# A change to a kernel

A Trainium2 kernel in raw Bass. Each change is traced through the code before it is run; then its result is given, and at the end why.

## The inputs

From the reference program:

~~~python
D_MODEL = 1024
BATCH = 1
SEQ = 256
DEPTH = 2
HEAD_DIM = 64
N_A_LAYERS = DEPTH // 2
N_B_LAYERS = DEPTH - N_A_LAYERS
DIFF_HEADS = D_MODEL // (2 * HEAD_DIM)
DIL_GROUPS = ((128, 1), (512, 4), (2048, 16))
N_GROUPS = len(DIL_GROUPS)
DIL_HEADS = D_MODEL // HEAD_DIM
D_FF = 4 * D_MODEL
ROPE_THETA = 10000.0
BLOCK = 128
LAM_STD = 0.1
EPS = 1e-6
MEM_LEN = 256
CONV_WIDTH = 256
CONV_K = 3
RET_HEADS = 4
RET_QK_DIM = 64
RET_V_DIM = 128
RET_CHUNK = 128
RET_QK = RET_HEADS * RET_QK_DIM
RET_V = RET_HEADS * RET_V_DIM
ROPE_BASE = 10000.0
SG_GROUPS = 4
SG_GROUP_DIM = 64
SG_WIDTH = SG_GROUPS * SG_GROUP_DIM
SG_CHUNK = 128
N_BRANCH = 3
XA_HEADS = 4
XA_HEAD_DIM = D_MODEL // XA_HEADS
D_FF_2 = -(-8 * D_MODEL // (3 * 256)) * 256
IN_WIDTHS = (CONV_WIDTH, CONV_WIDTH, CONV_WIDTH,
             RET_QK, RET_QK, RET_V, RET_V,
             2 * SG_WIDTH,
             N_BRANCH * D_MODEL)
IN_COLS = int(sum(IN_WIDTHS))
_drawn_inputs = setup_inputs
def setup_inputs(seed=0):
    out = dict(first_inputs(seed))
    for name, value in second_inputs(seed + 1).items():
        if name != "x":
            out[name + "_2"] = value
    return out
def setup_inputs(seed=0):
    import zlib
    import numpy as np
    out = dict(_drawn_inputs(seed))
    spreads = {}
    factors = {'a_k_gain': 3.268,
     'a_lam_q1': 8.0,
     'a_sub_gain': 2.84,
     'kv_norm': 8.0,
     'kv_k_gain': 8.0,
     'b_norm': 8.0,
     'b_q_gain': 8.0,
     'norm_mix_2': 3.604,
     'ret_gn_2': 8.0,
     'sg_ln_2': 8.0,
     'norm_xa_2': 8.0,
     'norm_mem_2': 8.0,
     'norm_ffn_2': 5.353,
     'final_norm_2': 2.854}
    for name, (base, spread) in spreads.items():
        noise = np.random.default_rng([zlib.crc32(name.encode()), seed]).standard_normal(out[name].shape)
        drawn = base * np.exp(spread * noise) if base else spread * noise
        out[name] = __import__('jax').numpy.asarray(drawn.astype(out[name].dtype))
    for name, factor in factors.items():
        out[name] = (out[name] * factor).astype(out[name].dtype)
    return out
~~~

## The kernel

This version passes the check below. Parts that the changes do not touch are left out, as marked.

~~~python
import math
from contextlib import ExitStack
import numpy as np
import concourse.bass as bass
from concourse import mybir
from concourse.alu_op_type import AluOpType as ALU
ACT = mybir.ActivationFunctionType
F32, F32R, BF16, I32 = mybir.dt.float32, mybir.dt.float32r, mybir.dt.bfloat16, mybir.dt.int32
X = mybir.AxisListType.X
P = 128
EPS = 1e-6
RAW, SPLIT = 3, 3
AHEAD = SPLIT - 1
TILE = 2048
# ... lines 15 to 28 left out
    def mark(self, name, key=None, by=1):
        s = self.sem(name)
        self.count[name] += by
        if key is not None:
            assert key not in self.seen, key
            self.seen[key] = (name, self.count[name])
        return s, by
    def at(self, *key):
        if self.known is None:
            self.asked.add(key)
            return self.sem("unknown"), 1
        name, value = self.known[key]
        return self.sem(name), value
# ... lines 42 to 61 left out
def build(nc, a, a_c, out, known):
    S, D = a["x"].shape[1:]
    T = S // P
# ... lines 65 to 70 left out
    with ctx:
        M = Marks(nc, ctx, known)
        mark, at = M.mark, M.at
# ... lines 74 to 80 left out
        whi = sb("whi", [P, SPLIT, TILE], F32R)
        wlo = sb("wlo", [P, SPLIT, TILE], F32R)
# ... lines 83 to 85 left out
        hT = [(h_both[:, :, 0, :], h_both[:, :, 1, :]), (sb("hT1_hi", [P, KD, S], F32R), sb("hT1_lo", [P, KD, S], F32R))]
# ... lines 87 to 93 left out
        st = sb("st", [P, 64])
        nw = sb("nw", [P, 4, 16])
        rst = sb("rst", [P, 8])
        rsp = sb("rsp", [P, T])
        msp = sb("msp", [P, 2, T])
        rqk = sb("rqk", [P, 2, T, 8])
        mx = sb("mx", [P, 8])
        power = sb("power", [P, 1])
# ... lines 102 to 113 left out
        ps = ctx.enter_context(nc.psum_tensor("ps", [P, 8, 512], F32))
        ACC, TB, SC, OB = 0, 2, 4, 6
        DN = [[SC, SC + 1], [OB, OB + 1]]
        ACCB = [[ACC], [ACC + 1]]
        SCB = [[SC], [SC + 1]]
        UP_FIRST, UP_LATER = (ACC, ACC + 1, OB, OB + 1), (TB, TB + 1, ACC, ACC + 1)
# ... lines 120 to 163 left out
        for half in range(2):
# ... lines 165 to 196 left out
        qkT = [take(4, S) for _ in range(2)]
# ... lines 198 to 251 left out
        gfin = kmf[:, 0:D]
        fin = vm
# ... lines 254 to 278 left out
        def settle(eng, ins, name, *key, by=1):
            ins.then_inc(*mark(name, key, by))
            eng.wait_ge(*at(*key))
# ... lines 282 to 293 left out
        A_UNITS, A_MEM, A_OUT = 12, 20, 24
        A_ROTATIONS = {2: (0, 0), 4: (0, 1), 8: (1, 0), 11: (1, 1)}
        MEM_TURNS, O_TURNS = {8: 0, 9: 1}, (A_FROM[0] + 12, A_MEM + 1)
        turned_at = {}
# ... lines 298 to 317 left out
        def _(sp):
# ... lines 319 to 321 left out
            for m, (kc, cols, srcs) in enumerate(tiles):
                slot = m % RAW
                if m >= RAW:
                    sp.wait_ge(*at("lo", m - RAW))
                view = raw[:, slot, :].rearrange("p (k n) -> p k n", k=kc)
                if m < 2:
                    for t in range(T):
                        last = sp.dma_start(x[:, t, m * 512:(m + 1) * 512], a["x"][0, t * P:(t + 1) * P, m * 512:(m + 1) * 512])
                        last.then_inc(*mark(f"x_loaded{m}", ("xload", m) if t == T - 1 else None, 16))
# ... lines 331 to 351 left out
            for t in range(T):
                for n in range(2):
                    cols = slice(n * 512, (n + 1) * 512)
                    sp.wait_ge(*at("final", t, n))
                    sp.dma_start(out[0, t * P:(t + 1) * P, cols], fin[:, t, cols]).then_inc(*mark("stored", ("stored", t, n), 16))
            sp.wait_ge(*at("stored", T - 1, 1))
        @block.tensor
        def _(pe):
# ... lines 360 to 377 left out
            def tile(h, k0, banks, start, stop, turned=None, free=None, mid=None, early=None, by_block=False, event="T free"):
                m = c.m
                kc, cols, _ = tiles[m]
                hi, lo = h
                if m not in PARTS:
                    pe.wait_ge(*at("lo", m))
                n = min(512, cols)
                halves = range(cols // n)
                for outer in range(T) if by_block else halves:
                    for inner in halves if by_block else range(T):
# ... lines 388 to 393 stand in the diff
                            if m in PARTS and t == 0 and k % (kc // PARTS[m]) == 0:
                                pe.wait_ge(*at(*part("lo", m, k * PARTS[m] // kc)))
                            w = k * cols + half * n
                            acc = ps[:, banks[t][half], 0:n]
                            wh, wl = whi[:, m % SPLIT, w:w + n], wlo[:, m % SPLIT, w:w + n]
                            xh, xl = hi[:, k0 + k, t * P:(t + 1) * P], lo[:, k0 + k, t * P:(t + 1) * P]
                            pe.matmul(acc, xh, wh, start=start and k == 0, stop=False)
                            pe.matmul(acc, xh, wl, start=False, stop=False)
                            ins = pe.matmul(acc, xl, wh, start=False, stop=stop and k == kc - 1)
                            if k == kc - 1:
                                ins.then_inc(*mark("products", ("acc", m, t, half)))
                            if m == 0 and t == 0 and k == 0:
                                x_half(0, 1)
                            if early is not None and t == half == 0 and k == kc - 1:
                                early()
                            if mid is not None and (half, t, k) == ((0, T - 1, kc // 2 - 1) if cols == n else (1, 0, kc - 1)):
                                mid()
                c.m += 1
            def chunk(h, turned=None, k0=0, k1=KD, hooks=(None, None), early=None, late=None):
                ch = c.ch
                free = (lambda t, half: ("acc free", ch - 1, t)) if ch else None
                for mid, first in zip(hooks, (early, late)):
                    if k0 < k1:
                        kc = tiles[c.m][0]
                        tile(h, k0, ACCB, k0 == 0, k0 + kc == KD, turned, free if k0 == 0 else None, mid, first)
                        k0 += kc
                if k0 == KD:
# ... lines 421 to 429 left out
            def unit_turn(i, s):
                for g in range(2):
                    pe.wait_ge(*at("rope", i, s))
                    transposes([qk_raw[s][:, t, k * P:(k + 1) * P] for k in (2 * g, 2 * g + 1) for t in range(T)])
                return c.tu
            def scores(i, p):
# ... lines 436 to 439 left out
                pe.wait_ge(*at("T free", uq[i] + p // 2))
                pe.wait_ge(*at("T free", uk[i] + p // 2))
                for t in range(T):
                    a0, b0 = SEGS[t]
                    for h in range(2):
                        r = slice(64 * h, 64 * h + 64)
                        pe.matmul(ps[:, SC + h, a0:b0], qkT[0][r, p, t * P:(t + 1) * P],
                                  qkT[1][r, p, 0:b0 - a0], start=t == 0, stop=False)
# ... lines 448 to 454 left out
            def av(i, p):
# ... lines 456 to 461 left out
                col = slice(p * P, (p + 1) * P)
                pe.matmul(ps[:, OB, col], prT[p % 2][:, 0, 0:P], v[:, 0, col], start=True, stop=True)
                pe.matmul(ps[:, OB + 1, col], prT[p % 2][:, 0, P:2 * P], v[:, 0, col], start=True, stop=False)
                ins = pe.matmul(ps[:, OB + 1, col], prT[p % 2][:, 0, 2 * P:3 * P], v[:, 1, col], start=False, stop=True)
                ins.then_inc(*mark("weighted", ("av", i, p)))
            uq, uk, up = {}, {}, {}
# ... lines 468 to 477 stand in the diff
                        scores(i, s - 2)
                    if 4 <= s <= 7:
                        up[(i, s - 4)] = turned_at["p", i, s - 4] = c.tu
                        turn_p(i, s - 4)
                    if 5 <= s <= 8:
                        av(i, s - 5)
                if n in MEM_TURNS:
                    half = MEM_TURNS[n]
                    turned_at["mem", half] = c.tu
# ... lines 487 to 492 stand in the diff
            bt, bu = {}, {}
            def b_turn(half, g, s):
                i = NA + G3 * half + g
                bt[half, g, s] = turned_at["b", half, g, s] = c.tu
                unit_turn(i, s)
            def b_scores(half, i):
# ... lines 499 to 510 left out
                mine = slice(t * P, (t + 1) * P)
                for g, keys, col in ((0, slice(0, S), slice(0, S)), (1, mine, slice(S, S + P)), (2, mine, slice(S + P, S + 2 * P))):
                    for h in range(2):
                        r = slice(64 * h, 64 * h + 64)
# ... lines 515 to 550 left out
            def up_chunk(turned=None, early=None, slot=None, n=0, mid=None, h=hT[0]):
                ch = c.ch
                hi, lo = h
                for k0 in (0, 4):
                    m = c.m
                    pe.wait_ge(*at("lo", m))
                    for nb in range(4):
                        if k0 == 0 and nb % 2 == 0:
                            pe.wait_ge(*at("acc free", ch - 1, nb // 2))
                        for k in range(4):
                            if turned is not None and nb == 0 and k % 2 == 0:
                                pe.wait_ge(*at("T free", turned + (k0 + k) // 2))
                            w = k * 512 + nb * P
                            acc = ps[:, ACC + nb // 2, (nb % 2) * S:(nb % 2 + 1) * S]
                            wh, wl = whi[:, m % SPLIT, w:w + P], wlo[:, m % SPLIT, w:w + P]
                            xh, xl = hi[:, k0 + k, :], lo[:, k0 + k, :]
                            pe.matmul(acc, wh, xh, start=k0 == k == nb % 2 == 0, stop=False)
                            pe.matmul(acc, wh, xl, start=False, stop=False)
                            ins = pe.matmul(acc, wl, xh, start=False, stop=k0 == 4 and k == 3 and nb % 2 == 1)
                        if nb % 2:
                            ins.then_inc(*mark("products", ("acc", m, nb // 2, 0)))
                        if early is not None and k0 == 0 and nb == 1:
                            early()
                        if mid is not None and nb == 1:
                            mid(n + k0 // 4)
                    c.m += 1
                    if k0 == 4:
                        c.ch += 1
                    if slot is not None:
                        slot(n + k0 // 4)
            def up_apart(banks, turned=None, early=None, second=False):
                ch = c.ch
                hi = hT[0][0]
                for k0 in (0, 4):
                    m = c.m
                    pe.wait_ge(*at("lo", m))
                    for nb in range(4):
                        if k0 == 0 and (nb % 2 == 0 or early is not None and nb < 2) and not (second and nb == 0):
                            pe.wait_ge(*at("acc free", ch - 1, nb if early is not None and nb < 2 else nb // 2))
                        for k in range(4):
                            if turned is not None and nb == 0 and k % 2 == 0:
                                pe.wait_ge(*at("T free", turned + (k0 + k) // 2))
# ... lines 593 to 595 left out
                        for k in range(4):
                            w = k * 512 + nb * P
                            ins = pe.matmul(ps[:, banks[nb], 0:S], wlo[:, m % SPLIT, w:w + P], hi[:, k0 + k, :], start=False,
                                            stop=k0 == 4 and k == 3)
                        if nb % 2:
                            ins.then_inc(*mark("products", ("acc", m, nb // 2, 0)))
                        if early is not None and k0 == 0 and nb == 1:
# ... lines 603 to 605 left out
            def mlp(v):
                G = FF // 512
                up_apart(UP_FIRST, tx[v], lambda: x_half(v, 1))
                for j in range(1, G + 1):
                    if j < G:
                        up_apart(UP_LATER, second=j == 1)
                    for i in range(2):
                        last = j == G and i == 1
                        pe.wait_ge(*at("up lo", v, j - 1, i))
                        tile(hT[1], 4 * ((j - 1) % 2) + 2 * i, DN, j == 1 and i == 0, last, None, None,
                             (lambda: x_half(v + 1, 0)) if last else None)
# ... lines 617 to 623 left out
            for n in range(A_UNITS):
                ch = c.ch
                free = (lambda t, half: ("acc free", ch - 1, t)) if ch and n % 2 == 0 else None
                tile(hT[0], 4 * (n % 2), ACCB, n % 2 == 0, n % 2 == 1, tx[0] if n < 6 else None, free)
                c.ch += n % 2
                a_slot(n)
            for n in range(2):
                if n == 0:
# ... lines 632 to 638 stand in the diff
                tile(hT[1], 4 * (n % 2), ACCB, n % 2 == 0, n % 2 == 1, None, free)
                c.ch += n % 2
                a_slot(n)
            ch = c.ch
            tile(hT[0], 0, ACCB, True, False, turned_at["o", 0], lambda t, half: ("acc free", ch - 1, t))
            a_slot(A_MEM)
            pe.wait_ge(*at("exp", NA - 1, 3))
            tile(hT[0], 0, SCB, True, False, None, None, None, lambda: o_turn(1))
            a_slot(A_MEM + 1)
# ... lines 648 to 652 left out
            for n in range(B_PRODUCTS):
# ... lines 654 to 663 left out
                if n == 1:
                    for t in range(T):
                        pe.wait_ge(*at("sumsq", 2, t))
# ... lines 667 to 697 left out
            for l in range(L2):
# ... lines 699 to 797 left out
                def xa_values(h):
                    pe.wait_ge(*at("T free", up_[h]))
                    if h >= 2:
                        pe.wait_ge(*at("xo lo", l, h - 2))
# ... lines 802 to 831 left out
                for h in range(2):
                    pe.wait_ge(*at("xo lo", l, h))
# ... lines 834 to 859 left out
        def _(act):
# ... lines 861 to 863 left out
            def split(m):
# ... lines 865 to 867 left out
                if m >= SPLIT:
                    act.wait_ge(*at("acc", m - SPLIT, T - 1, tiles[m - SPLIT][1] // 1024))
                sc.activation(whi[:, m % SPLIT, :], raw[:, m % RAW, :], CP).then_inc(*mark("hi_ready", ("hi", m)))
            def split_part(m, j):
                act.wait_ge(*at(*part_landed(m, j)))
                cols = part_of(m, j)
                sc.activation(whi[:, m, cols], raw[:, m, cols], CP).then_inc(*mark("hi_ready", part("hi", m, j)))
# ... lines 875 to 898 left out
            def kv_hi(n):
                for k in range(4 * n, 4 * n + 4):
                    u = turned_at["b x"] + k // 2
                    act.wait_ge(*at("b in", u))
                    ins = sc.activation(by_position(hT[1][0][:, k, :]), by_token(ps[:, bank_of(u), k % 2 * S:(k % 2 + 1) * S]), CP,
                                        scale=gcol("kv", k))
                    if k % 2:
                        ins.then_inc(*mark("hi_turned", ("kv hi", u)))
            def plain(dst, n=512):
                u = c.tu
                act.wait_ge(*at("T", u))
                b = ps[:, TB + u % 2, 0:n]
                if len(dst.shape) == 3:
                    b = b.rearrange("p (k s) -> p k s", k=dst.shape[1])
                sc.activation(dst, b, CP).then_inc(*mark("turned_a", ("T free", u)))
                c.tu += 1
            def skip(n=1):
                c.tu += n
            def stats(v, junk):
                for t in range(T):
                    for n in range(2):
                        act.wait_ge(*at(*x_ready(v, t, n)))
                    if t:
                        act.wait_ge(*at("sumsq", v, t - 1))
                    sc.activation(junk, x[:, t, :], ACT.Square, accum_out=st[:, t:t + 1]).then_inc(
# ... lines 924 to 930 left out
            def out_of_acc(fn, dst, rs=None, n=512, ts=range(T)):
# ... lines 932 to 934 left out
                for t in ts:
                    act.wait_ge(*at("acc", m, t, 0))
                    scale = 1.0 if rs is None else rs[0][:, t:t + 1]
# ... lines 938 to 968 left out
            def b_hook(hook):
# ... lines 970 to 985 left out
                if hook in B_MEM_TURNS:
# ... lines 987 to 989 left out
                    for k in range(4 * B_MEM_TURNS[hook], 4 * B_MEM_TURNS[hook] + 4):
                        sc.activation(hT[0][0][:, k, :], mem2[:, k, :], CP, scale=gcol("mem1", k)).then_inc(
                            *mark("memory_hi", ("mem 2 hi", k)))
            def b_products(n):
                if n < B_PRODUCTS:
# ... lines 995 to 1004 left out
                    for tt in range(T):
                        act.wait_ge(*at("acc free", c.ch - 1, tt))
                        act.wait_ge(*(at("sq read", i, 0) if s else at("sq read", i - 1, 1)))
                        sc.activation(sq[:, tt, :], qk_raw[s][:, tt, :], ACT.Square).then_inc(
                            *mark("squares", ("sq", i, s, tt)))
                elif n < B_PRODUCTS + 4:
# ... lines 1011 to 1013 left out
                    for b in range(2):
                        act.wait_ge(*at("acc", MB + n, b, 0))
                        sc.activation(k2s[k][:, b, :], ps[:, ACC + b, :], CP).then_inc(*mark("acc_out_a", ("acc free", c.ch, b)))
# ... lines 1017 to 1032 left out
            def mlp(v, l):
                G = FF // 512
                for j in range(G + 1):
                    if j < G:
# ... lines 1037 to 1042 left out
                        for b in range(2):
# ... lines 1044 to 1046 left out
                            first = (UP_LATER if j else UP_FIRST)[2 * b]
                            sc.activation(up_c[:, b, :].rearrange("p (k s) -> p k s", k=2), ps[:, first:first + 2, S:2 * S], CP).then_inc(
# ... lines 1049 to 1065 left out
            split_part(0, 0)
            turn(2, hT[0], lambda k: gcol("a_norm", 2 + k), 2)
            for j in range(1, PARTS[0]):
                split_part(0, j)
            x_half(0, 1)
# ... lines 1071 to 1083 stand in the diff
                if n in MEM_TURNS:
                    half = MEM_TURNS[n]
                    c.tu = turned_at["mem", half]
                    for k in range(4 * half, 4 * half + 4, 2):
                        u = c.tu
# ... lines 1089 to 1095 left out
            def a_products(n):
                if n < A_UNITS:
# ... lines 1098 to 1108 left out
                    for tt in range(T):
# ... lines 1110 to 1114 left out
                        sc.activation(sq[:, tt, :], qk_raw[s][:, tt, :], ACT.Square).then_inc(
                            *mark("squares", ("sq", i, s, tt)))
                elif n < A_UNITS + 4:
                    k = 4 * ((n - A_UNITS) // 2)
                    for b in range(2):
                        act.wait_ge(*at("acc", n, b, 0))
                        sc.activation(kms[:, k + 2 * b:k + 2 * b + 2, :].rearrange("p k s -> p (k s)"), ps[:, ACC + b, :], CP).then_inc(
# ... lines 1122 to 1124 left out
                else:
                    k = (n - A_UNITS - 4) // 2
# ... lines 1127 to 1130 left out
            def a_squares(i):
# ... lines 1132 to 1138 left out
                for t in range(T):
# ... lines 1140 to 1142 left out
                    sc.activation(sq[:, t, :], src, ACT.Square).then_inc(*mark("squares", ("o sq", i, t)))
            for n in range(A_OUT):
                for i in range(NA):
                    if 0 <= n - A_FROM[i] - 3 < 4:
                        exps(i, n - A_FROM[i] - 3)
                    if n == A_FROM[i] + 9:
                        a_squares(i)
                if n == 1:
                    c.m += 1
# ... lines 1152 to 1157 stand in the diff
                        *mark("masks", ("masks",)))
                if n % 2 and 1 < n < A_MEM:
                    a_products(n)
                if n == 5:
                    act.wait_ge(*at("lam dots"))
                    sc.activation(lamt[:, 2:4], lamt[:, 0:2], ACT.Exp).then_inc(*mark("lam_exps", ("lam exps",)))
                a_turned(n)
                if n == 2:
                    act.wait_ge(*at("mem"))
                    for t in range(T):
                        if t:
                            act.wait_ge(*at("sumsq m", 0, t - 1))
                        sc.activation(wide[:, T * D:T * D + D], memr[:, t, :], ACT.Square, accum_out=st[:, 4 + t:5 + t]).then_inc(
                            *mark("sumsq", ("sumsq m", 0, t)))
                if n == 5:
                    act.wait_ge(*at("rs mem", 0))
                    for t in range(T):
                        act.wait_ge(*at("sumsq m", 0, t))
                        ins = sc.activation(memr[:, t, :], memr[:, t, :], CP, scale=rst[:, 4 + t:5 + t])
# ... lines 1177 to 1204 left out
            junk2 = pnf[:, 4608:5632]
            for l in range(L2):
# ... lines 1207 to 1235 left out
                for gi in range(6):
# ... lines 1237 to 1255 left out
                    if gi == 3:
                        for t in range(T):
                            act.wait_ge(*at("ret centred", l, t))
                            sc.activation(rop[:, t, :], on[:, t, :], ACT.Square).then_inc(
# ... lines 1260 to 1277 left out
                def xq_hi(h):
                    act.wait_ge(*at("acc", c.m - 1, h % 2, 0))
                    sc.activation(q_hi[:, 2 * h:2 * h + 2, :].rearrange("p k s -> p (k s)"), ps[:, ACC + h % 2, :], CP).then_inc(
                        *mark("q_hi", ("q hi", l, h)))
                def xexps(h):
# ... lines 1283 to 1285 left out
                    for t in range(T):
                        ins = sc.activation(px[h % 2][:, t, :], ps[:, SC + h % 2, t * S:(t + 1) * S], ACT.Exp, scale=rst[:, 4 + t:5 + t],
                                            bias=mx[:, 4 + t:5 + t] if h % 2 else mx[:, 2 + t:3 + t],
                                            accum_out=st[:, 8 + 2 * h + t:9 + 2 * h + t])
# ... lines 1290 to 1327 left out
                for j in range(NG + 1):
                    if j < NG:
                        if j:
                            tick()
                        else:
                            begin(v + 2, junk2)
                        tick()
                        m = c.m - 1
                        for b in range(2):
# ... lines 1337 to 1339 left out
                            first = (UP_LATER if j else UP_FIRST)[2 * b]
                            sc.activation(f_low[b], ps[:, first:first + 2, S:2 * S], CP).then_inc(*mark("low_products", ("ff low", l, j, b)))
                        if j == 0:
                            act.wait_ge(*at("r turned", l))
                            sc.activation(r_row, ps[:, SC, 0:S], CP).then_inc(*mark("row_scales_turned", ("r row", l)))
# ... lines 1345 to 1348 left out
                        sc.activation(hT[1][0][:, k:k + 2, :], f_u, CP).then_inc(*mark("ff_hi", ("ff hi", l, j)))
                        c.ch += 1
                    if j:
                        tick()
                x_half(v + 3, 0)
# ... lines 1354 to 1364 stand in the diff
                part_ = fin[:, 0, n * 512:(n + 1) * 512]
                sc.activation(part_, part_, CP, scale=rsp[:, 0:1]).then_inc(*mark("final_ready_a", ("final", 0, n)))
            act.wait_ge(*at("root", 1))
            act.wait_ge(*at("gained", 1, 1))
            sc.activation(fin[:, 1, 512:1024], fin[:, 1, 512:1024], CP, scale=rsp[:, 1:2]).then_inc(
# ... lines 1370 to 1372 left out
        def _(dve):
            c = Walk()
            vec = nc.vector
            def split(m):
# ... lines 1377 to 1380 left out
                vec.tensor_tensor(wlo[:, m % SPLIT, :], raw[:, m % RAW, :], whi[:, m % SPLIT, :], ALU.subtract).then_inc(
                    *mark("lo_ready", ("lo", m)))
            def split_part(m, j):
                dve.wait_ge(*at(*part_landed(m, j)))
                dve.wait_ge(*at(*part("hi", m, j)))
                cols = part_of(m, j)
                vec.tensor_tensor(wlo[:, m, cols], raw[:, m, cols], whi[:, m, cols], ALU.subtract).then_inc(
                    *mark("lo_ready", part("lo", m, j)))
# ... lines 1389 to 1391 left out
            def lo_of(hi, lo, gain=None, n=512, by_place=False):
                u = c.tu
                dve.wait_ge(*at("T hi", u))
                b = ps[:, bank_of(u), 0:n].rearrange("p (k s) -> p k s", s=S)
# ... lines 1396 to 1405 left out
            def turn(nk, h, gain=None, first=0, by_place=False):
                for g in range(nk // 2):
                    hi, lo = [b[:, first + 2 * g:first + 2 * g + 2, :] for b in h]
# ... lines 1409 to 1412 left out
            def kv_lo(n):
                for k in range(4 * n, 4 * n + 4):
                    u = turned_at["b x"] + k // 2
                    dve.wait_ge(*at("kv hi", u))
                    hi, lo = [by_position(h[:, k, :]) for h in hT[1]]
# ... lines 1418 to 1437 left out
            def row_rms(v):
                for t in range(T):
                    dve.wait_ge(*at("sumsq", v, t))
# ... lines 1441 to 1446 left out
            def heads_rms(i, s):
                for t in range(T):
                    dve.wait_ge(*at("sq", i, s, t))
                if i or s:
                    dve.wait_ge(*(at("mean sq", i, 0) if s else at("mean sq", i - 1, 1)))
# ... lines 1452 to 1506 left out
            def scale_o(i):
                dve.wait_ge(*at("ro", i))
                for t in range(T):
                    o = heads(nat[:, t, 512 * i:512 * i + 512], P)
                    src = heads(ps[:, OB + t, :], P) if i else o
                    vec.tensor_tensor(o, src, bc(st[:, 48 + 4 * t:52 + 4 * t], 2, P), ALU.mult).then_inc(
# ... lines 1513 to 1556 left out
            def add_chunk(v, n, m):
                for t in range(T):
                    dve.wait_ge(*at("acc", m, t, 0))
                    xx = x[:, t, n * 512:(n + 1) * 512]
                    vec.tensor_tensor(xx, ps[:, ACC + t, :], xx, ALU.add).then_inc(*mark("residual", ("x", v, t, n)))
# ... lines 1562 to 1571 left out
            def down_to_x(v, scale=None):
# ... lines 1573 to 1581 left out
                last = c.m
# ... lines 1583 to 1586 left out
            def mlp(v, l):
                G = FF // 512
                for j in range(G + 1):
                    if j == 0:
                        x_half(v, 1)
                    if j < G:
                        tick()
                        tick()
                        for b in range(2):
# ... lines 1596 to 1598 left out
                            first = (UP_LATER if j else UP_FIRST)[2 * b]
# ... lines 1600 to 1605 left out
                        for b in range(2):
                            dve.wait_ge(*at("up hi", v, j, b))
                            k = 4 * (j % 2) + 2 * b
                            hi, lo = [h[:, k:k + 2, :].rearrange("p k s -> p (k s)") for h in hT[1]]
# ... lines 1610 to 1659 left out
            for n in range(A_OUT):
# ... lines 1661 to 1695 left out
                if n in MEM_TURNS:
                    half = MEM_TURNS[n]
                    c.tu = turned_at["mem", half]
                    for k in range(4 * half, 4 * half + 4, 2):
                        dve.wait_ge(*at("mem kept", c.tu))
                        hi, lo = [h[:, k:k + 2, :] for h in hT[1]]
# ... lines 1702 to 1708 left out
                vec.tensor_tensor(xx, ps[:, SC + t, :], xx, ALU.add).then_inc(*mark("residual", ("x", 1, t, 1)))
            mlp(1, 0)
            for n in range(B_OUT):
# ... lines 1712 to 1720 left out
                first = second = None
                if 0 < n <= B_PRODUCTS:
# ... lines 1723 to 1726 left out
                    elif kind != "v":
                        first, second = (lambda: rotate_heads(i, s)), (lambda: rotate_sums(i, s))
# ... lines 1729 to 1735 left out
                if n == B_PRODUCTS + 1:
                    dve.wait_ge(*at("b o hi"))
                    hi, lo = [h[:, 0:4, :].rearrange("p k s -> p (k s)") for h in hT[1]]
# ... lines 1739 to 1745 left out
                vec.tensor_tensor(xx, ps[:, SC + t, :], xx, ALU.add).then_inc(*mark("residual", ("x", 3, t, 1)))
            mlp(3, 1)
            for l in range(L2):
# ... lines 1749 to 1785 left out
                for gi in range(6):
# ... lines 1787 to 1793 left out
                    if gi == 0:
                        for t in range(T):
                            dve.wait_ge(*at("sig g", l, t))
                            g_ = pn[:, t, 1792:2304]
                            vec.tensor_tensor(g_, g_, gates[:, t, 2560:3072], ALU.mult).then_inc(*mark("silu_ready", ("silu", l, t)))
# ... lines 1799 to 1808 left out
                        for t in range(T):
                            vv = pn[:, t, 2560:2816]
                            vec.scalar_tensor_tensor(vv, vv, st[:, 58 + t:59 + t], sgln, ALU.mult, ALU.mult).then_inc(
# ... lines 1812 to 1822 left out
                    if gi == 2:
                        for t in range(T):
                            dve.wait_ge(*at("ret out", l, t))
                            o = heads(on[:, t, :], P)
                            mean = st[:, 24 + 4 * t:28 + 4 * t]
                            settle(dve, vec.tensor_reduce(mean, o, X, ALU.add), "gn_steps", "gn", l, t, 0)
                            settle(dve, vec.tensor_scalar(mean, mean, 1.0 / P, None, ALU.mult), "gn_steps", "gn", l, t, 1)
                            vec.tensor_tensor(o, o, bc(mean, 2, P), ALU.subtract).then_inc(*mark("gn_steps", ("ret centred", l, t)))
# ... lines 1831 to 1849 left out
                def gated(b, gate, m, n, ts=range(T)):
                    for t in ts:
# ... lines 1852 to 1854 left out
                        vec.tensor_tensor(d, ps[:, DN[t][n], :], gg, ALU.mult).then_inc(
                            *mark("gated_branch", ("y", l, b, t, n)))
                def merge(b, gate, n, ts=range(T)):
                    for t in ts:
# ... lines 1859 to 1861 left out
                        vec.tensor_tensor(d, d, gg, ALU.add).then_inc(
# ... lines 1863 to 1873 left out
                last = c.m
# ... lines 1875 to 1883 left out
                def memory_lo(loaded, lo, hi, hi_key, key):
                    dve.wait_ge(*at(hi_key, l))
                    vec.tensor_tensor(lo, loaded, hi, ALU.subtract).then_inc(*mark("memory_lo", (key, l)))
# ... lines 1887 to 1893 left out
                def xq_lo(h):
                    dve.wait_ge(*at("q hi", l, h))
                    hi, lo = [b[:, 2 * h:2 * h + 2, :].rearrange("p k s -> p (k s)") for b in (q_hi, q_lo)]
                    vec.tensor_tensor(lo, ps[:, ACC + h % 2, :], hi, ALU.subtract).then_inc(*mark("q_split", ("q split", l, h)))
# ... lines 1898 to 1919 left out
                def xo_lo(h):
                    dve.wait_ge(*at("xo hi", l, h))
                    hi, lo = [b[:, 2 * h:2 * h + 2, :].rearrange("p k s -> p (k s)") for b in hT[1]]
                    vec.tensor_tensor(lo, ps[:, OB + h % 2, :], hi, ALU.subtract).then_inc(*mark("o_split", ("xo lo", l, h)))
# ... lines 1924 to 1955 left out
                for t in range(T):
                    dve.wait_ge(*at("acc", turned_at["xa tile", l], t, 0))
                    xx = x[:, t, 512:1024]
                    vec.tensor_tensor(xx, ps[:, SC + t, :], xx, ALU.add).then_inc(*mark("residual", ("x", v + 2, t, 1)))
                o = 2 * ((v + 2) % 2)
                for j in range(NG + 1):
                    if j < NG:
# ... lines 1963 to 1969 left out
                        for b, f in enumerate((f_a, f_b)):
                            first = (UP_LATER if j else UP_FIRST)[2 * b]
                            dve.wait_ge(*at("ff low", l, j, b))
                            settle(dve, vec.tensor_tensor(f, ps[:, first:first + 2, 0:S], f_low[b], ALU.add), "ff_sums", "acc free", c.ch, b)
# ... lines 1974 to 1981 left out
                        hi, lo = [h[:, 2 * (j % 2):2 * (j % 2) + 2, :] for h in hT[1]]
                        vec.tensor_tensor(lo, f_u, hi, ALU.subtract).then_inc(*mark("ff_lo", ("ff lo", l, j)))
                        c.ch += 1
                    if 0 < j < NG:
                        tick()
                if l < L2 - 1:
                    down_to_x(v + 3)
            v = VMIX[L2 - 1] + 3
# ... lines 1990 to 1999 stand in the diff
            vec.tensor_scalar(fin[:, 1, 0:512], fin[:, 1, 0:512], rsp[:, 1:2], None, ALU.mult).then_inc(
                *mark("final_ready_v", ("final", 1, 0)))
            assert c.m == NT
        @block.gpsimd
        def _(pool):
            g_ = nc.gpsimd
            def rotate(src, d_a, d_b, cos, sin, name, key):
                g_.tensor_tensor(d_a, src, cos, ALU.mult)
                g_.tensor_tensor(d_b[:, :, 0:32], src[:, :, 32:64], sin[:, :, 0:32], ALU.mult)
                settle(pool, g_.tensor_tensor(d_b[:, :, 32:64], src[:, :, 0:32], sin[:, :, 32:64], ALU.mult), name, *key, "r0")
                g_.tensor_tensor(src, d_a, d_b, ALU.add).then_inc(*mark(name, key))
            def head_roots(i, s):
# ... lines 2012 to 2015 left out
                if i < NA:
                    ins = g_.tensor_scalar(rr, st[:, 24:40], 1.0 / 64, EPS, ALU.mult, ALU.add)
                else:
                    for t in range(T):
                        ins = g_.tensor_scalar(rqk[:, s, t], st[:, 24 + 8 * t:32 + 8 * t], 1.0 / 64, msp[:, 1, t:t + 1], ALU.mult, ALU.add)
                settle(pool, ins, "mean_squares", "mean sq", i, s)
                g_.tensor_tensor(rr, rr, power[:].to_broadcast([P, 16]), ALU.pow).then_inc(*mark("head_scales", ("rqk", i, s)))
            def b_shares(half, i):
                pool.wait_ge(*at("b rec", half, i))
                g_.tensor_scalar(b_pr[i % 2][:, 1, :], b_pr[i % 2][:, 1, :], b_rec[:, i % 2, 1:2], None, ALU.mult).then_inc(
                    *mark("shares", ("b prob", half, i)))
            settle(pool, g_.memset(power[:], -0.5), "power_set", "power")
            for i in range(NA):
                for s in range(2):
                    head_roots(i, s)
                    if i == s == 0:
                        for t in range(T):
                            pool.wait_ge(*at("sumsq m", 0, t))
                        settle(pool, g_.tensor_scalar(rst[:, 4:6], st[:, 4:6], 1.0 / D, EPS, ALU.mult, ALU.add), "memory_root", "mem mean")
                        g_.tensor_tensor(rst[:, 4:6], rst[:, 4:6], power[:].to_broadcast([P, T]), ALU.pow).then_inc(
# ... lines 2036 to 2043 left out
            g_.tensor_tensor(st[:, 48:56], st[:, 48:56], power[:].to_broadcast([P, 8]), ALU.pow).then_inc(*mark("o_roots", ("ro", 0)))
# ... lines 2045 to 2050 left out
            pool.wait_ge(*at("row mean"))
            settle(pool, g_.tensor_scalar(msp[:, 1], msp[:, 0], EPS, None, ALU.mult), "row_scales", "row eps")
            g_.tensor_tensor(rsp[:], msp[:, 0], power[:].to_broadcast([P, T]), ALU.pow).then_inc(*mark("row_scales", ("rsp",)))
# ... lines 2054 to 2073 left out
            for l in range(L2):
# ... lines 2075 to 2078 left out
                for t in range(T):
                    pool.wait_ge(*at("mix out", l, 0, t))
                    g_.tensor_tensor(pn[:, t, 0:256], pn[:, t, 256:512], pn[:, t, 0:256], ALU.mult).then_inc(*mark("conv_in", ("z", l, t)))
# ... lines 2082 to 2090 left out
                pool.dma_start(vmf, mem_values[l]).then_inc(*mark("mem_back", ("mem back", l), 16))
                for t in range(T):
                    pool.wait_ge(*at("sumsq", VMIX[l] + 1, t))
                settle(pool, g_.tensor_scalar(rst[:, 4:6], st[:, 0:T], 256.0 / D, 256 * EPS, ALU.mult, ALU.add), "xroots", "xmean", l)
                settle(pool, g_.tensor_tensor(rst[:, 4:6], rst[:, 4:6], power[:].to_broadcast([P, T]), ALU.pow), "xroots", "xpow", l)
# ... lines 2096 to 2107 stand in the diff
def shape_constants(S, G3):
    T = S // P
    f = np.float32
    inv = (f(1.0) / (f(10000.0) ** (np.arange(0, 64, 2, dtype=f) / f(64)))).astype(f)
    ang = (np.arange(S, dtype=f)[:, None] * inv[None, :]).astype(f)
# ... lines 2113 to 2115 left out
    q, k = np.arange(S)[:, None], np.arange(S)[None, :]
# ... lines 2117 to 2136 left out
def kernel(**inputs):
    import concourse.bacc as bacc
    from concourse.bass_utils import run_bass_kernel_spmd
    S, G3 = inputs["x"].shape[1], inputs["kv_k_gain"].shape[0]
# ... lines 2141 to 2158 left out
~~~

## The check

Each version is built for the chip and then run in the instruction-level simulator with its race detector on. The run must end, and the outputs must be finite and agree with the reference within bounds. A version can fail by a data race, a semaphore race, a deadlock, NaN or inf, wrong values, a read of memory that it has not written, or a refusal by the build. The simulator fills memory that was never written with NaN and refuses most reads of bytes that still belong to an earlier tile. The race detector takes semaphore waits and drains, with what follows from them, as order. Queue order serves between TensorE's matmuls and transposes, except in the row-tile case below; on another engine it does not order a compute instruction's write after an earlier compute instruction's read, whatever the distance. It also counts as data races, when nothing orders them, two engines on one PSUM bank and 32-partition quadrant, reads included; two matmuls from different row tiles of one tiling mode into one bank and quadrant; and two Pool instructions in which different Q7 cores both read or both write the same 16 partitions, the cores being counted from each operand's start partition. A wait on an engine's compute instruction covers its earlier compute instructions. Most reads of SBUF or PSUM bytes last written under another tensor's name are refused, padding included.

## Change 1, to the kernel above

~~~diff
--- before.py
+++ after.py
@@ -388,6 +388,18 @@
                         t, half = (outer, inner) if by_block else (inner, outer)
                         if free is not None:
                             pe.wait_ge(*at(*free(t, half)))
+                        if by_block and t == half == 1:
+                            for part_ in range(2):
+                                for k in range(kc):
+                                    w = k * cols + half * n + part_ * S
+                                    acc = ps[:, ACC if part_ else banks[t][half], 0:S]
+                                    wh, wl = whi[:, m % SPLIT, w:w + S], wlo[:, m % SPLIT, w:w + S]
+                                    xh, xl = hi[:, k0 + k, t * P:(t + 1) * P], lo[:, k0 + k, t * P:(t + 1) * P]
+                                    pe.matmul(acc, xh, wh, start=part_ == 1 and k == 0, stop=False)
+                                    pe.matmul(acc, xh, wl, start=False, stop=False)
+                                    ins = pe.matmul(acc, xl, wh, start=False, stop=k == kc - 1)
+                                ins.then_inc(*mark("products", ("acc", m, t, half) if part_ else ("acc first", m)))
+                            continue
                         for k in range(kc):
                             if turned is not None and t == half == 0 and k % 2 == 0:
                                 pe.wait_ge(*at(event, turned + (k0 + k) // 2))
@@ -468,10 +480,10 @@
             def a_slot(n):
                 for i in range(NA):
                     s = n - A_FROM[i]
-                    if s == 0:
+                    if s == 0 and i == 0:
                         uq[i] = turned_at["q", i] = c.tu
                         unit_turn(i, 0)
-                    if s == 1:
+                    if s == 1 and i == 0:
                         uk[i] = turned_at["k", i] = c.tu
                         unit_turn(i, 1)
                     if 2 <= s <= 5:
@@ -487,6 +499,13 @@
                     turn(memr[:, :, half * 512:half * 512 + 512], 4, lambda g: [("mem scaled",)])
                 if n == O_TURNS[0]:
                     o_turn(0)
+            def a_inside(n):
+                if n == A_UNITS:
+                    uq[1] = turned_at["q", 1] = c.tu
+                    unit_turn(1, 0)
+                if n == A_UNITS + 1:
+                    uk[1] = turned_at["k", 1] = c.tu
+                    unit_turn(1, 1)
             def o_turn(i):
                 turned_at["o", i] = c.tu
                 turn(nat[:, :, i * 512:i * 512 + 512], 4, lambda g: [("o", i, t) for t in range(T)])
@@ -632,7 +651,7 @@
                     for half in range(2):
                         for g in range(2):
                             pe.wait_ge(*at("T free", turned_at["mem", half] + g))
-                up_chunk(None, None, a_slot, A_UNITS + 2 * n, None, hT[1])
+                up_chunk(None, None, a_slot, A_UNITS + 2 * n, a_inside, hT[1])
             for n in range(A_UNITS + 4, A_MEM):
                 ch = c.ch
                 free = (lambda t, half: ("acc free", ch - 1, t)) if n % 2 == 0 else None
@@ -1071,13 +1090,15 @@
             for j in range(PARTS[1]):
                 split_part(1, j)
             stats(0, sq.rearrange("p t c -> p (t c)"))
+            def heads_turned(s, i):
+                c.tu = turned_at["qk"[s], i]
+                for g in range(2):
+                    plain(qkT[s][:, 2 * g:2 * g + 2, :].rearrange("p k s -> p (k s)"))
             def a_turned(n):
                 for i in range(NA):
                     s = n - A_FROM[i]
-                    if s in (0, 1):
-                        c.tu = turned_at["qk"[s], i]
-                        for g in range(2):
-                            plain(qkT[s][:, 2 * g:2 * g + 2, :].rearrange("p k s -> p (k s)"))
+                    if s in (0, 1) and i == 0:
+                        heads_turned(s, i)
                     if 4 <= s <= 7:
                         c.tu = turned_at["p", i, s - 4]
                         plain(prT[s % 2][:, 0, :], 384)
@@ -1152,6 +1173,8 @@
                     a_products(n)
                     c.m -= 1
                 tick()
+                if n in (A_UNITS, A_UNITS + 1):
+                    heads_turned(n - A_UNITS, 1)
                 if n == 0:
                     act.wait_ge(*at("constants 2"))
                     sc.activation(maskb[:], wide[:, 0:384 + 2 * 512], CP).then_inc(
@@ -1354,11 +1377,18 @@
             v = VMIX[L2 - 1] + 3
             for t in range(T):
                 for n in range(2):
+                    if t == n == 1:
+                        continue
                     act.wait_ge(*at("x", v, t, n))
                     if t or n:
                         act.wait_ge(*(at("sumsq half", t, 0) if n else at("sumsq half", t - 1, 1)))
                     sc.activation(junk2[:, 0:512], x[:, t, n * 512:(n + 1) * 512], ACT.Square, scale=D ** -0.5,
                                   accum_out=st[:, 2 * t + n:2 * t + n + 1]).then_inc(*mark("sumsq", ("sumsq half", t, n)))
+            for part_ in range(2):
+                act.wait_ge(*at("x last", part_))
+                act.wait_ge(*(at("sumsq first") if part_ else at("sumsq half", 1, 0)))
+                sc.activation(junk2[:, 0:S], x[:, 1, 512 + part_ * S:512 + (part_ + 1) * S], ACT.Square, scale=D ** -0.5,
+                              accum_out=st[:, 3 + part_:4 + part_]).then_inc(*mark("sumsq", ("sumsq half", 1, 1) if part_ else ("sumsq first",)))
             act.wait_ge(*at("root", 0))
             for n in range(2):
                 act.wait_ge(*at("gained", 0, n))
@@ -1990,10 +2020,21 @@
             dve.wait_ge(*at("gfin"))
             for t in range(T):
                 for n in range(2):
+                    if t == n == 1:
+                        continue
                     cols = slice(n * 512, (n + 1) * 512)
                     dve.wait_ge(*at("acc", c.m, t, n))
                     settle(dve, vec.tensor_tensor(x[:, t, cols], ps[:, DN[t][n], :], x[:, t, cols], ALU.add), "residual", "x", v, t, n)
                     vec.tensor_tensor(fin[:, t, cols], x[:, t, cols], gfin[:, cols], ALU.mult).then_inc(*mark("gained", ("gained", t, n)))
+            for part_ in range(2):
+                cols = slice(512 + part_ * S, 512 + (part_ + 1) * S)
+                dve.wait_ge(*(at("acc", c.m, 1, 1) if part_ else at("acc first", c.m)))
+                if part_ == 0:
+                    settle(dve, vec.tensor_tensor(x[:, 1, 512:1024], ps[:, DN[1][1], :], x[:, 1, 512:1024], ALU.add), "residual", "x last", 0)
+                else:
+                    settle(dve, vec.tensor_tensor(x[:, 1, cols], ps[:, ACC, 0:S], x[:, 1, cols], ALU.add), "residual", "x last", 1)
+                vec.tensor_tensor(fin[:, 1, cols], x[:, 1, cols], gfin[:, cols], ALU.mult).then_inc(
+                    *mark("gained", ("gained", 1, 1) if part_ else ("gained first",)))
             c.m += 1
             dve.wait_ge(*at("root", 1))
             dve.wait_ge(*at("gained", 1, 0))
@@ -2096,12 +2137,16 @@
                 g_.tensor_scalar(rst[:, 6:8], rst[:, 4:6], -1.0, 0.0, ALU.mult, ALU.add).then_inc(*mark("xroots", ("xroot", l)))
             pool.wait_ge(*at("x", VMIX[L2 - 1] + 2, T - 1, 1))
             pool.dma_start(gfin, a["final_norm_2"].partition_broadcast(P)).then_inc(*mark("final_gain_loaded", ("gfin",), 16))
-            for t in range(T):
-                for n in range(2):
-                    pool.wait_ge(*at("sumsq half", t, n))
-                settle(pool, g_.tensor_scalar(msp[:, 0, t:t + 1], st[:, 2 * t:2 * t + 1], st[:, 2 * t + 1:2 * t + 2], EPS, ALU.add, ALU.add),
-                       "row_scales", "mean", t)
-                g_.tensor_tensor(rsp[:, t:t + 1], msp[:, 0, t:t + 1], power[:], ALU.pow).then_inc(*mark("row_scales", ("root", t)))
+            for n in range(2):
+                pool.wait_ge(*at("sumsq half", 0, n))
+            settle(pool, g_.tensor_scalar(msp[:, 0, 0:1], st[:, 0:1], st[:, 1:2], EPS, ALU.add, ALU.add), "row_scales", "mean", 0)
+            g_.tensor_tensor(rsp[:, 0:1], msp[:, 0, 0:1], power[:], ALU.pow).then_inc(*mark("row_scales", ("root", 0)))
+            pool.wait_ge(*at("sumsq half", 1, 0))
+            pool.wait_ge(*at("sumsq first"))
+            settle(pool, g_.tensor_scalar(msp[:, 0, 1:2], st[:, 2:3], st[:, 3:4], EPS, ALU.add, ALU.add), "row_scales", "mean", 1)
+            pool.wait_ge(*at("sumsq half", 1, 1))
+            settle(pool, g_.tensor_scalar(msp[:, 0, 1:2], msp[:, 0, 1:2], st[:, 4:5], None, ALU.add), "row_scales", "mean", 2)
+            g_.tensor_tensor(rsp[:, 1:2], msp[:, 0, 1:2], power[:], ALU.pow).then_inc(*mark("row_scales", ("root", 1)))
         M.seen.update({key: M.seen[event] for key, event in same.items()})
         assert M.asked <= M.seen.keys(), sorted(map(str, M.asked - M.seen.keys()))
     return M.seen
~~~

### Trace

**Step 1. Hunks in order.**
- PE `tile`: with `by_block` and t = half = 1, the block splits into two 256-column parts. Part 0 goes to `banks[1][1]` and part 1 to bank ACC (0). New key `("acc first", m)`.
- PE `a_slot`: the q and k turns stay only for i = 0.
- PE `a_inside`: the i = 1 turns at n = 12 and 13, through the `mid` hook of `up_chunk`, using the TB banks.
- ACT: `heads_turned(s, i)` is factored out and called for i = 1 after `tick()` at n = 12 and 13.
- ACT tail: the last quarter's sum of squares becomes two, into `st` columns 3 and 4.
- DVE tail: the last residual add becomes two, with keys `("x last", 0/1)` and `("gained first",)`.
- Pool tail: three terms are added for t = 1.

**Step 2. The last products tile.** Each D_FF_2 chunk is 256 wide (2816 = 11 × 256), and TILE = 2048 with cols = 1024 gives kc = 2. For part 0, k = 0, w = 512; for part 0, k = 1, w = 1536. For part 1, w = 768 and 1792, ending at 2048. All slices are 256 wide and inside the slot. Each k issues the same three products as before.

**Step 3. Does the split lose the earlier sum for columns 256:512?** Bank DN[1][1] = OB+1 = 7 holds the earlier chunks' sum over all 512 columns. Part 0 adds the last chunk to columns 0:256 with start False, since `start=part_ == 1 and k == 0`. Part 1 puts the last chunk for the other 256 columns into ACC, fresh. DVE's first add takes all of `ps[:, DN[1][1], :]`, so x[768:1024] receives the old sum. The second adds `ps[:, ACC, 0:S]` to `x[:, 1, 768:1024]`. The total is complete, and nothing is added twice.

**Step 4. Written-bits.** `start` on ACC clears bits only in bank 0, by the Trainium skill's PSUM page, so bank 7 keeps its group. Columns 256:512 of bank 7 are read with no `stop` of their own; that page says `last_mm` has no observable effect on hardware and that hardware allows a synchronised read of a partial sum. The value is sound.

**Step 5. Is ACC free when part 1 starts?** The last up chunk used UP_LATER = (TB, TB+1, ACC, ACC+1). For b = 1, `first` is ACC, read by ACT ("ff low") and by DVE in the settled `f` add. The chain then goes to `f_u`, "ff hi" and "ff lo". The last tile multiplies that chunk's hi and lo, so it must follow these. Its caller, including where `by_block` is passed, is in left-out lines; the printed consumers fit only the final tile.

**Step 6. Bank conflict at the tail?** While PE writes bank 0, DVE reads bank 7. While PE writes bank 7, DVE reads DN[0][0], DN[0][1] and DN[1][0], which are 4, 5 and 6. DVE waits `("acc first", c.m)` before bank 7 and `("acc", c.m, 1, 1)` before bank 0. The increments sit on the matmuls themselves, which complete in order on PE.

**Step 7. x, fin and ACT.** DVE's add for part 0 is settled on "x last" 0, then `fin` columns 512:768 are formed. Part 1 writes x[768:1024], while ACT squares x[512:768]: disjoint. The ACT junk writes overlap, and each is preceded by a wait: part 0 on `sumsq half 1 0`, part 1 on `sumsq first`. The final ACT scaling reads fin[512:1024] after `gained 1 1`, which as the later DVE increment covers "gained first".

**Step 8. Does `st[:, 4:5]` clobber anything live?** Column 4 held the memory sum, read by Pool early. In each second-part layer the printed Pool reads are `st[:, 0:T]`, and `st[:, 8+...]` takes the softmax sums. No late printed reader of column 4 exists.

**Step 9. Pool.** For t = 1, Pool waits for `sumsq half 1 0` and `sumsq first`, then forms st2 + st3 + EPS, settled. It waits for `sumsq half 1 1`, adds st4, settles again, then does the pow. Every column is written before its read. The in-place `tensor_scalar` with a [P,1] operand and None second has the same form as `b_shares`. Key ("mean", 2) is new, so `mark` does not assert. The value is the whole mean square plus EPS.

**Step 10. Moved turns on PE.** `up_chunk(None, None, a_slot, A_UNITS + 2 * n, a_inside, hT[1])` calls `mid` after nb = 1: 12 and 13 for n = 0, then 14 and 15, which do nothing. `uq[1]` and `uk[1]` exist before any `scores(1, p)` provided its first slot is 13 or later. A_FROM is left out. Rotation (1, 1) at 11 and the original k turn at A_FROM[1] + 1 suggest A_FROM[1] at 11 or above; then scores(1, 0) comes at 13 or later, and slot(13) follows mid(13).

**Step 11. Is qkT of i = 0 still needed?** ACT overwrites `qkT[0]` after waiting on the transposes of mid(12). scores(0, 3) is issued at slot A_FROM[0] + 5. If that slot is at most 11, PE order and the T wait cover it. A_FROM[0] = 7 would break this. Rotation (0, 1) at 4 suggests 4 to 6, but the line is not printed, so a doubt remains.

**Step 12. Deadlock over TB banks?** PE order is q1 (two turns), slot 12's p turn if any, k1 (two), then slot 13's. ACT at n = 12 runs `heads_turned(0, 1)` and then `a_turned(12)`; at n = 13 it first runs `a_products(13)`, which waits for `acc 13` b = 0 and 1. The b = 1 products follow mid(13) on PE. mid(13) needs the banks of turns drained by ACT at n = 12, and rope (1, 1), started by DVE's slot-11 rotation. It does not need ACT's n = 13 work. Two banks hold both k1 turns, so PE reaches nb = 3. ACT then drains k1 and the p turn in PE's order. No cycle appears. The body of `transposes` is left out.

**Step 13. Banks inside `up_chunk`.** The turns write TB and TB+1; the chunk writes ACC and ACC+1. The interruption comes between nb = 1 and nb = 2, and no `start` touches the other's bank. `at` values follow the marks, so the reordered "T free" increments on ACT stay consistent.

**Step 14. Weighing.** The most suspicious access is DVE's full-width read of bank 7 in a half-width step; it closes by `start=part_ == 1 and k == 0`, which leaves the old sum in the other half. The residual risk is the unprinted A_FROM and the final tile's caller. The forecast is a pass.

Verdict before the run: it passes the check (chance of passing: 85 in 100).

### Result

The version passed the check. It also gave the right result on a Trainium2 chip.

## Why change 1 passed

A near version failed with a data race:

~~~text
PsumBankConflict: PSUM bank conflict (core 0): DVE READ(ps) and the earlier PE WRITE(ps) both use PSUM bank 7, partitions 0-31, and nothing orders them: the earlier instruction is PE instruction #8943 and engine DVE is only synchronized with PE instructions through #8937.
Prior Instruction I-10882 :  PE Matmult out=[dt.float32@ps_set+3840:[[4096, 128], [1, 256]]] in=[dt.float32r@whi_set+1792:[[6144, 128], [1, 256]], dt.float32r@hT1_lo_set+384:[[2048, 128], [1, 128]]] start_tensor_calc=False stop_tensor_calc=True tile_size=(128, 128) tile_position=(0, 0)  update:S[products]++1
[cut]
~~~

From that version to this one:

~~~diff
--- before.py
+++ after.py
@@ -393,10 +393,10 @@
                                 for k in range(kc):
                                     w = k * cols + half * n + part_ * S
-                                    acc = ps[:, banks[t][half], part_ * S:(part_ + 1) * S]
+                                    acc = ps[:, ACC if part_ else banks[t][half], 0:S]
                                     wh, wl = whi[:, m % SPLIT, w:w + S], wlo[:, m % SPLIT, w:w + S]
                                     xh, xl = hi[:, k0 + k, t * P:(t + 1) * P], lo[:, k0 + k, t * P:(t + 1) * P]
-                                    pe.matmul(acc, xh, wh, start=False, stop=False)
+                                    pe.matmul(acc, xh, wh, start=part_ == 1 and k == 0, stop=False)
                                     pe.matmul(acc, xh, wl, start=False, stop=False)
-                                    ins = pe.matmul(acc, xl, wh, start=False, stop=part_ == 1 and k == kc - 1)
+                                    ins = pe.matmul(acc, xl, wh, start=False, stop=k == kc - 1)
                                 ins.then_inc(*mark("products", ("acc", m, t, half) if part_ else ("acc first", m)))
                             continue
@@ -2030,6 +2030,8 @@
                 cols = slice(512 + part_ * S, 512 + (part_ + 1) * S)
                 dve.wait_ge(*(at("acc", c.m, 1, 1) if part_ else at("acc first", c.m)))
-                settle(dve, vec.tensor_tensor(x[:, 1, cols], ps[:, DN[1][1], part_ * S:(part_ + 1) * S], x[:, 1, cols], ALU.add),
-                       "residual", "x last", part_)
+                if part_ == 0:
+                    settle(dve, vec.tensor_tensor(x[:, 1, 512:1024], ps[:, DN[1][1], :], x[:, 1, 512:1024], ALU.add), "residual", "x last", 0)
+                else:
+                    settle(dve, vec.tensor_tensor(x[:, 1, cols], ps[:, ACC, 0:S], x[:, 1, cols], ALU.add), "residual", "x last", 1)
                 vec.tensor_tensor(fin[:, 1, cols], x[:, 1, cols], gfin[:, cols], ALU.mult).then_inc(
                     *mark("gained", ("gained", 1, 1) if part_ else ("gained first",)))
~~~

The easiest place to break is the last product block. DVE starts the residual add after `("acc first", m)`, while PE is still issuing part 1. The near version sent part 1 to `ps[:, banks[t][half], part_ * S:(part_ + 1) * S]`, the upper half of the same bank. The PE write in the message starts at element 3840 = 7 × 512 + 256, which is bank 7, columns 256 to 511. DVE was ordered only through #8937. Part 1 is 2 × 3 = 6 matmuls, so #8943 is its last. The DVE side is likely the add for part 0, which read columns 0 to 255; the message does not name that instruction. Disjoint columns do not help: the rule, in the message and in the Trainium skill's PSUM page, goes by bank and 32-partition quadrant.

In this version `acc = ps[:, ACC if part_ else banks[t][half], 0:S]` puts part 1 in bank 0, so PE has left bank 7 once `acc first` is met. `start=part_ == 1 and k == 0` starts bank 0 afresh and leaves bank 7's group alone. Bank 7 keeps the earlier chunks' sum for the upper columns, which the full add over `ps[:, DN[1][1], :]` collects. The second add brings in only the last chunk, from `ps[:, ACC, 0:S]`, after `("acc", c.m, 1, 1)`. No term is lost or doubled.

The trace in hindsight. The forecast was right. Steps 3 and 6 decided it: the total is complete, and DVE reads bank 7 while PE writes bank 0.

Step 12 is false in "at n = 13 it first runs `a_products(13)`". On ACT, `heads_turned(n - A_UNITS, 1)` stands directly after `tick()`, ahead of `a_products(n)`. The k turns are therefore drained before the waits on `acc` 13, and PE does not depend on both turns fitting in the two banks.

Steps 10 and 11 rested on the left-out `A_FROM`, step 5 on the left-out caller, and step 12 on the unseen body of `transposes`. The pass settles step 11's doubt for this build: the scores of i = 0 are not spoiled by the moved turns.

To carry over. When a PSUM result is split so that another engine can read its first part early, check that the later part's matmuls write a different bank, since disjoint columns of one bank and quadrant still conflict. Where the part moves to a fresh bank, check also that the old bank's earlier partial sum for those columns is still added exactly once.
